# Two-layer trunk: top-k latent attention, gated delta rule, squared-ReLU MLPs

A Trainium2 kernel in Tile, and a series of changes to it. Each change is traced through the code, then its result is given.

The kernel runs 1024 tokens as two halves of 512 columns, with the 1024 features spread over eight tiles of 128 partitions. Weights stream through `Ring` buffers: `prefetch` loads a chunk into `raw` by DMA, ScalarE copies its high part, GpSimd forms the remainder, and `mm3` multiplies the parts in three matmuls per tile. Generators such as `topk`, `attend` and the MLP fill are stepped in turn, so that the search and the attention are interleaved with dense matmuls. RMS scales come from matmuls of squares with `self.ones`, which leave one sum per token in PSUM. Tile derives the semaphores and the slot waits from the order in which the code writes and reads each tile.

## The inputs

The reference program's inputs, by name, type and shape:

~~~text
x: float32 [1, 1024, 1024]
mix_norm: float32 [2, 1024]
mlp_norm: float32 [2, 1024]
w_ff1: float32 [2, 1024, 4096]
w_ff2: float32 [2, 4096, 1024]
ev_w_in: float32 [1, 1024, 1736]
ev_kv_norm: float32 [1, 128]
ev_w_uk: float32 [1, 128, 64]
ev_w_uv: float32 [1, 128, 64]
ev_pool_w: float32 [1, 4, 128, 128]
ev_pool_scale: float32 [1, 512]
ev_w_out: float32 [1, 1024, 1024]
od_w_in: float32 [1, 1024, 4112]
od_conv_w: float32 [1, 4, 3072]
od_a_log: float32 [1, 8]
od_dt_bias: float32 [1, 8]
od_o_norm: float32 [1, 128]
od_w_out: float32 [1, 1024, 1024]
final_norm: float32 [1024]
~~~

## The kernel

This version passes the check below. Parts that the changes do not touch are left out, as marked.

~~~python
from collections import deque
from contextlib import ExitStack, nullcontext
from itertools import chain
import numpy as np
import concourse.bass as bass
import concourse.tile as tile
from concourse import mybir
from concourse._compat import with_exitstack
F32 = mybir.dt.float32
F32R = mybir.dt.float32r
BF16 = mybir.dt.bfloat16
I32 = mybir.dt.int32
U32 = mybir.dt.uint32
U16 = mybir.dt.uint16
AF = mybir.ActivationFunctionType
OP = mybir.AluOpType
P = 128
D = 1024
L = 1024
HL = 512
KT = D // P
NH = 8
EPS = 1e-6
NEG = -1e30
FF = 4096
T_COLS, T_ROWS = 5.6, 1.4
TOPK = 256
LEVELS = (2, 4, 8, 16, 32, 64)
STAGGER = 8
FILL = (5.6, 4.7)
BANKS = {"even": {"g": 2, "o": 1, "s": 1, "t": 4}, "odd": {"g": 2, "o": 1, "d": 2, "t": 3}}
C_ID, C_ALL = 0, P
C_SWAP, C_CAUS = 0, P
C_WSEL = 3 * P
C_CNT = C_WSEL + 8
C_EVEN = C_CNT + 64
C_TRI, C_DM, C_LM, C_M1, C_I32, C_LV = 0, P, 2 * P, 3 * P, 3 * P + 32, 3 * P + 64
C_ODD = C_LV + 16 * 4
R_MIX = 0
R_MLP = 16
R_FIN = 32
R_PSC = 40
R_KVN = 44
R_ON = 45
R_CONV = 46
R_ALOG = R_CONV + 96
R_DT = R_ALOG + 8
R_N = R_DT + 8
def const_tables():
    i = np.arange(P)
    a, b = i[:, None], i[None, :]
    c = np.zeros((P, C_ALL), np.float32)
    c[:, C_ID:C_ID + P] = a == b
    e = np.zeros((P, C_EVEN), np.float32)
    e[:, C_SWAP:C_SWAP + P] = a == (b ^ 32)
    e[:, C_CAUS + P:C_CAUS + 2 * P] = np.where(b <= a, 0.0, NEG)
    for h in range(8):
        e[64 + h, C_WSEL + h] = 1.0
    for g, w in enumerate((2, 4, 8, 16)):
        e[:, C_CNT + 16 * g:C_CNT + 16 * (g + 1)] = 1.0 / np.minimum(np.arange(16) + 1, w).astype(np.float32)
    o = np.zeros((P, C_ODD), np.float32)
    o[:, C_TRI:C_TRI + P] = a <= b
    o[:, C_DM:C_DM + P] = np.where(b >= a, 0.0, NEG)
    o[:, C_LM:C_LM + P] = np.where(b < a, 0.0, -NEG)
    at, cols = a % 32, np.arange(32)[None, :]
    o[:, C_M1:C_M1 + 32] = -((at % 2 == 1) & (cols == at - 1)).astype(np.float32)
    o[:, C_I32:C_I32 + 32] = at == cols
    for n, lv in enumerate(LEVELS[:4]):
        odd = cols[(cols // lv) % 2 == 1][None, :]
        o[:, C_LV + 16 * n:C_LV + 16 * (n + 1)] = (at // (2 * lv) == odd // (2 * lv)) & ((at // lv) % 2 == 0)
    r = np.arange(40)[:, None]
    sel = (r % 32 == np.arange(8)[None, :]).astype(np.float32)
    return {"ca": c, "ce": e, "co": o, "cs": sel}
def rope_table():
    inv = np.float32(10000.0) ** (-np.arange(0, 64, 2, dtype=np.float32) / np.float32(64))
    ang = np.arange(L, dtype=np.float32)[:, None] * inv[None, :].astype(np.float32)
    p = np.arange(P)
    cos = np.cos(ang).T[p % 32]
    sin = np.sin(ang).T[p % 32] * np.where((p % 64) < 32, -1.0, 1.0).astype(np.float32)[:, None]
    t = np.stack([cos, sin], axis=1).astype(np.float32)
    return np.ascontiguousarray(t.reshape(P, 2, 2, HL).transpose(2, 0, 1, 3).reshape(2, P, 2 * HL))
KEYS = ["ckv", "kiwi"] + [("qi", p) for p in range(4)]
EVEN_A = KEYS + [("u", 0), ("u", 1), ("u", 2), ("q", 0), ("u", 3), ("q", 1), ("q", 2), ("q", 3)]
EVEN_B = KEYS + [("u", p) for p in range(4)] + [("q", p) for p in range(4)]
HELD = 2
BESIDE = (4.0, 2.6, 2.8, 9.0, 3.0)
class Ring:
    def __init__(self, pool, name, n, cols, usual=None):
        self.pool, self.name, self.n, self.cols, self.usual = pool, name, n, cols, usual or cols
        self.count, self.loads = 0, deque([0] * max(1, n // 2), maxlen=max(1, n // 2))
    def get(self, dtype=F32, cols=None):
        c = cols or self.usual
        self.count += 1
        assert c * mybir.dt.size(dtype) <= 4 * self.cols
        return self.pool.tile([P, c], dtype, name=self.name, tag=self.name, bufs=self.n)
    def parts(self):
        return self.get(F32R)
class Trunk:
    def __init__(self, ctx, tc, I, out):
        self.tc, self.nc, self.I, self.out = tc, tc.nc, I, out
        nc = self.nc
        self.stack = ctx
        cp = self.pool("consts")
        self.sm = self.pool("small", 2)
        nc.scalar.preload_act_table_set("exp_and_others")
        self.ca = cp.tile([P, C_ALL], F32, name="ca")
        self.prm = cp.tile([P, R_N], F32, name="prm")
        self.ident, self.ones = self.ca[:, C_ID:C_ID + P], cp.tile([P, 2], F32, name="ones")
        nc.gpsimd.memset(self.ones, 1.0)
        wp = self.pool("weights")
        self.W, self.WM, self.raw = Ring(wp, "w", 2, 512), Ring(wp, "wm", 4, 512), Ring(wp, "raw", 4, 512)
        mp = self.pool("common")
        self.X, self.Y, self.T = Ring(mp, "x", 8, 1024), Ring(mp, "y", 4, 1024), Ring(mp, "temps", 5, 528, 512)
        self.H = [Ring(mp, f"h{n}", 8, 512) for n in range(2)]
        self.act, self.acts, self.searching = self.Y, deque(maxlen=3), True
        self.background, self.masked, self.pace, self.solo = [], {0, 1}, 3, False
    def pool(self, name, bufs=1, stack=None, side=None):
        return (stack or self.stack).enter_context(
            self.tc.tile_pool(name=name, bufs=bufs, side=side, reuse_waits="tile"))
    def c(self, at, n=P):
        return self.cx[:, at:at + n]
    def banks(self, name, stack):
        self.n_banks = BANKS[name]
        self.ps = stack.enter_context(self.tc.tile_pool(name=f"psum {name}", bufs=1, space=bass.MemoryType.PSUM,
                                                        reuse_waits="tile"))
    def bank(self, tag="t"):
        tag = tag if tag in self.n_banks else "t"
        return self.ps.tile([P, 512], F32, name=f"ps_{tag}", tag=tag, bufs=self.n_banks[tag])
    def small(self, n, name, bufs=2):
        return self.sm.tile([P, n], F32, name=name, tag=name, bufs=bufs)
    def copy(self, out, in_):
        self.nc.scalar.activation(out, in_, AF.Copy)
    def rest(self, lo, full, hi, pool=True):
        eng = self.nc.gpsimd if pool else self.nc.vector
        eng.tensor_tensor(lo, full, hi.bitcast(F32), op=OP.subtract)
    def split(self, out, full, pool=True):
        self.copy(out[:, 0:512], full)
        self.rest(out[:, 512:1024], full, out[:, 0:512], pool)
    def plan(self, **streams):
        self.queue = {n: deque(t) for n, t in streams.items()}
        self.ready = {n: deque() for n in streams}
        self.rings, self.ahead, self.loaded = {}, {}, 0
        for n in streams:
            self.room(n, self.WM if n == "m" else self.W)
    def room(self, st, *rings, ahead=None):
        self.rings[st] = rings
        self.ahead[st] = sum(r.n // 2 for r in set(rings)) - 1 if ahead is None else ahead
    def prefetch(self, st, n):
        nc = self.nc
        while self.queue[st] and len(self.ready[st]) < n:
            key, src, cols = self.queue[st].popleft()
            rings = self.rings[st]
            ring = min(rings, key=lambda r: r.loads[0])
            self.loaded += 1
            ring.loads.append(self.loaded)
            hi, lo = ring.get(F32R)[:, :cols], ring.get(F32R)[:, :cols]
            full = self.raw.get()[:, :cols]
            nc.sync.dma_start(full, src)
            self.copy(hi, full)
            self.rest(lo, full, hi)
            self.ready[st].append((key, hi, lo, ring))
    def chunk(self, key, st="a"):
        self.prefetch(st, 1)
        k, hi, lo, _ = self.ready[st].popleft()
        assert k == key, (k, key)
        self.prefetch(st, self.ahead[st])
        return hi, lo
    def columns(self, key, st="a", cols=P):
        for n in range(2):
            yield [t.rearrange("p (k c) -> p k c", k=KT // 2) for t in self.chunk((key, n), st)]
    def last_matmul(self):
        return next(i for i in reversed(self.nc.cur_bb.bb.instructions) if i.engine == mybir.EngineType.PE)
    def tick(self, n=1):
        for _ in range(n):
            for g in list(self.background):
                if self.step_background(g) is self:
                    self.background.remove(g)
    def step_background(self, g):
        with self.tc.high_priority(offset=50) if self.searching else nullcontext():
            return next(g, self)
    def drain(self):
        while self.background:
            self.tick()
    def mm3(self, ps, wh, wl, xh, xl, start, stop):
        mm = self.nc.tensor.matmul
        mm(ps, wh, xh, start=start, stop=False)
        mm(ps, wh, xl, start=False, stop=False)
        mm(ps, wl, xh, start=False, stop=stop)
    def project(self, key, x, cols=P, tag="g", st="a"):
        ps = self.bank(tag)
        for n, w in enumerate(self.columns(key, st, cols)):
            for j in range(KT // 2):
                k = n * KT // 2 + j
                self.mm3(ps[:cols], w[0][:, j], w[1][:, j], x[k][:, 0:512], x[k][:, 512:1024], k == 0, k == KT - 1)
        self.tick(self.pace)
        return ps
    def rsqrt(self, m, n, out=None):
        v = self.nc.vector
        y = self.small(n, "rs_y") if out is None else out
        t = self.small(n, "rs_t")
        v.tensor_scalar(t.bitcast(I32), m.bitcast(I32), 1, None, op0=OP.logical_shift_right)
        v.tensor_scalar(y.bitcast(I32), t.bitcast(I32), -1, 0x5F3759DF, op0=OP.mult, op1=OP.add)
        for _ in range(3):
            v.scalar_tensor_tensor(t, y, -0.5, y, op0=OP.mult, op1=OP.mult)
            v.tensor_tensor(t, t, m, op=OP.mult)
            v.scalar_tensor_tensor(y, t, 1.5, y, op0=OP.add, op1=OP.mult)
        return y
    def over_partitions(self, cols):
        ps = self.bank()
        for c in range(4):
            self.nc.tensor.transpose(ps[:, c * P:(c + 1) * P], cols[:, c:c + 1].to_broadcast([P, P]), self.ident)
        return ps
    def rstd(self, sq, n):
        return self.over_partitions(self.rstd_cols(sq, n))
    def rstd_cols(self, sq, n, out=None):
        ps = self.bank()
        self.add_columns(ps, sq, True, True)
        return self.rstd_of(ps, n, out)
    def add_columns(self, ps, sq, start, stop):
        for c in range(4):
            self.nc.tensor.matmul(ps[:, 2 * c:2 * c + 2], sq[:, c * P:(c + 1) * P], self.ones[:, 0:2],
                                  start=start and c == 0, stop=stop and c == 3)
    def summed_squares(self, h):
        ps = self.bank()
        for k, t in enumerate(h):
            sq = self.T.get()
            self.nc.scalar.activation(sq, t, AF.Square)
            self.add_columns(ps, sq, k == 0, k == KT - 1)
        return ps
    def rstd_of(self, ps, n, out=None):
        nc = self.nc
        m = self.small(4, "rs_m")
        nc.vector.tensor_scalar(m, ps[:, :8].rearrange("p (c x) -> p c x", x=2)[:, :, 0], 1.0 / n, EPS,
                                op0=OP.mult, op1=OP.add)
        return self.rsqrt(m, 4, out)
    def norm_scale(self, h, sums=False):
        if sums:
            return self.over_partitions(self.rstd_of(self.summed_squares(h), D))
        return self.rstd(self.squares(h), D)
    def squares(self, h):
        acc = None
        for t in h:
            acc = self.add_square(acc, t)
        return acc
    def add_square(self, acc, t):
        sq = self.T.get()
        self.nc.scalar.activation(sq, t, AF.Square)
        if acc is None:
            return sq
        self.nc.vector.tensor_tensor(acc, acc, sq, op=OP.add)
        return acc
    def norm(self, h, gain, ring=None):
        return self.normed(h, gain, self.norm_scale(h, True), ring)
    def normed(self, h, gain, r, ring=None):
        x = []
        for k in range(KT):
            f = self.T.get()
            self.nc.vector.scalar_tensor_tensor(f, h[k], self.prm[:, gain + k:gain + k + 1], r, op0=OP.mult, op1=OP.mult)
            s = (ring or self.X).parts()
            self.split(s, f, k % 2 == 0)
            x.append(s)
        return x
    def rotate(self, p, ps2, s, p_in_psum=False):
        nc = self.nc
        cos, sin = self.ropes[s][:, 0:512], self.ropes[s][:, 512:1024]
        t1, r = self.T.get(), self.T.get()
        (nc.vector if p_in_psum else nc.gpsimd).tensor_tensor(t1, p, cos, op=OP.mult)
        nc.vector.tensor_tensor(r, ps2, sin, op=OP.mult)
        nc.vector.tensor_tensor(r, r, t1, op=OP.add)
        return r
    def key_stacks(self, r, ring):
        s = ring.parts()
        self.split(s, r, False)
        return s
    def query_stacks(self, p, s, ring):
        nc = self.nc
        r = self.rotate(*p, s)
        q = ring.parts()
        a, b = q[:, 0:512], q[:, 512:1024]
        self.copy(a[0:64], r[0:64])
        self.copy(b[64:128], r[64:128])
        eng = nc.vector if s else nc.gpsimd
        eng.tensor_tensor(a[64:128], r[0:64], a[0:64].bitcast(F32), op=OP.subtract)
        eng.tensor_tensor(b[0:64], r[64:128], b[64:128].bitcast(F32), op=OP.subtract)
        return q
    def scores(self, q, j, keys, n, i):
        out = []
        for c in range(i // 4 + 1):
            w = min(512, (i + 1) * P - c * 512)
            ps = self.bank()
            lhs = q[:, n * 512 + j * P:n * 512 + (j + 1) * P]
            for v in range(2):
                self.nc.tensor.matmul(ps[:, :w], lhs, keys[c][:, v * 512:v * 512 + w], start=v == 0, stop=v == 1)
            out.append((c * 512, w, ps))
        return out
    def gained(self, h, k, x):
        nc, gain = self.nc, self.prm[:, R_MIX + k:R_MIX + k + 1]
        t = self.X.parts()
        nc.scalar.activation(t[:, 0:512], h[k], AF.Copy, scale=gain)
        nc.vector.scalar_tensor_tensor(t[:, 512:1024], h[k], gain, t[:, 0:512].bitcast(F32), op0=OP.mult, op1=OP.subtract)
        x.append(t)
    def even_scales(self, ps):
        r = self.rstd_of(ps, D, self.small(4, "even_r"))
        n8 = self.small(4, "even_n8")
        self.nc.vector.tensor_scalar(n8, r, -0.125, None, op0=OP.mult)
        r8 = self.small(4, "even_r8")
        self.nc.vector.tensor_scalar(r8, r, 0.125, None, op0=OP.mult)
        self.scales.append((r, n8, r8))
    def even_first(self):
        nc = self.nc
        nc.sync.dma_start(self.prm, self.I["prm"])
        h, x = [self.H[0].get() for _ in range(KT)], []
        self.h[0] = h
        load = lambda k: nc.sync.dma_start(h[k], self.I["xt"][k * P:(k + 1) * P, 0:HL])
        load(0)
        keys, ws = (("ckv", P), ("kiwi", 72)), [[], []]
        pss = [self.bank("g") for _ in keys]
        sums = self.bank()
        for k in range(KT):
            if k < 4:
                self.prefetch("a", k + 1)
                t, n = self.ready["a"][k], k // 2
                ws[n].append([w.rearrange("p (k c) -> p k c", k=KT // 2) for w in t[1:3]])
            if k + 1 < KT:
                load(k + 1)
            if k == 3:
                nc.sync.dma_start(self.ca, self.I["ca"])
            if k == KT - 2:
                nc.sync.dma_start(self.cx, self.I["ce"])
            self.gained(h, k, x)
            sq = self.T.get()
            nc.scalar.activation(sq, h[k], AF.Square)
            self.add_columns(sums, sq, k == 0, k == KT - 1)
            for n in range(2):
                for kk in range(k + 1) if (n, k) == (1, 3) else () if n and k < 3 else (k,):
                    w, j = ws[n][kk // 4], kk % 4
                    self.mm3(pss[n][:keys[n][1]], w[0][:, j], w[1][:, j], x[kk][:, 0:512],
                             x[kk][:, 512:1024], kk == 0, kk == KT - 1)
        for key, _ in keys:
            for n in range(2):
                self.chunk((key, n))
        self.even_scales(sums)
        pss.append(self.project(EVEN_A[2], x, tag="t"))
        self.copy(self.rb, self.over_partitions(self.scales[0][0]))
        return x, pss
    def even_second(self):
        nc = self.nc
        hs = []
        for k in range(0, KT, 2):
            t = self.PB.get().rearrange("p (k t) -> p k t", k=2)
            nc.sync.dma_start(t, self.I["xt"][k * P:(k + 2) * P, HL:L].rearrange("(k p) t -> p k t", k=2))
            hs += [t[:, 0], t[:, 1]]
        self.even_scales(self.summed_squares(hs))
        return hs
    def even_latent(self, s, ps):
        nc = self.nc
        sq, cf = self.T.get(), self.A.get()
        nc.vector.tensor_tensor(cf, ps, self.rb, op=OP.mult)
        nc.scalar.activation(sq, cf, AF.Square)
        yield
        rope = self.RO.get()
        nc.sync.dma_start(rope, self.I["rope"][s])
        self.ropes.append(rope)
        y = self.rstd_cols(sq, P)
        yield
        r = self.over_partitions(y)
        nc.vector.scalar_tensor_tensor(cf, cf, self.prm[:, R_KVN:R_KVN + 1], r, op0=OP.mult, op1=OP.mult)
        yield
        p1, p2 = self.bank(), self.bank()
        nc.tensor.matmul(p1, self.wkv[:, 0:128], cf, start=True, stop=True)
        nc.tensor.matmul(p2, self.wkv[:, 128:256], cf, start=True, stop=True)
        self.kst.append(self.key_stacks(self.rotate(p1, p2, s, True), self.KS))
        pv = self.bank()
        for j in range(4):
            nc.tensor.matmul(pv[:, j * 64:(j + 1) * 64], cf[:, j * P:(j + 1) * P], self.wkv[:, 256:320],
                             start=True, stop=True)
        va = self.VA.get()
        self.copy(va, pv[:, :256])
        self.vau.append(va)
    def even_index_keys(self, s, ps):
        nc = self.nc
# ... lines 382 to 384 left out
        p1, p2 = self.bank(), self.bank()
        for ps, w in ((p1, self.ident), (p2, self.c(C_SWAP))):
            for at in (0, 64):
                nc.tensor.matmul(ps[at:at + 64], w[:64, 0:64], kw[:64], start=True, stop=True)
# ... lines 389 to 398 left out
    def swapped(self, ps, raw=False):
        pc = ps
        if not raw:
            pc = self.A.get()
            self.copy(pc, ps)
        ps2 = self.A.get()
        for at in range(0, P, 32):
            self.nc.sync.dma_start(ps2[at:at + 32], pc[at ^ 32:(at ^ 32) + 32])
        return pc, ps2
    def even_index(self, s, p, ps):
        pc = self.swapped(ps)
        yield
        self.qis.append(self.query_stacks(pc, s, self.Y))
        if s == 0:
            yield
            for _ in self.index_scores(s, p):
                pass
    def index_scores(self, s, p):
# ... lines 417 to 442 left out
        if p == 3:
            self.drain()
            self.background.append(self.topk((4, 5, 6, 7), 2) if s else self.topk((2, 3), 1))
            self.pace = 0 if s else 3
    def even_kept(self, s, key, ps):
        raw = self.H[1].get()
        self.copy(raw, ps)
        self.kept.append((key, raw))
        yield
    def even_query(self, s, p, ps):
        pc = self.swapped(ps, s == 1)
        yield
        self.qs[s].append(self.query_stacks(pc, s, self.Q))
    def even_pool(self, s, g, ps):
# ... lines 457 to 477 left out
        if s == 0:
            nc.vector.tensor_tensor(pl[:, 0:16], cur[:, 16:32], self.c(C_CNT + 16 * g, 16), op=OP.mult)
            nc.vector.tensor_tensor(pl[:, 0:16], pl[:, 0:16], u[:, 16:32], op=OP.subtract)
        pp = self.Y.parts()
# ... lines 482 to 489 left out
        nc.scalar.activation(pl, py, AF.Copy, scale=self.prm[:, R_PSC + g:R_PSC + g + 1])
        self.yb[s].append(pl)
    def even_steps(self, s, x, keys, first=()):
        first = deque(first)
        late = {"ckv": self.even_latent, "kiwi": self.even_index_keys, "qi": self.even_index, "u": self.even_pool,
                "q": self.even_query}
        for key in keys:
            name, *n = [key] if isinstance(key, str) else key
            ps = first.popleft() if first else self.project(key, x, 72 if name == "kiwi" else P)
            g = self.even_kept(s, key, ps) if s and name in "uq" else late[name](s, *n, ps)
            next(g)
            self.step_late()
            self.late.append(g)
            yield
    def step_late(self):
        for g in list(self.late):
            if next(g, self) is self:
                self.late.remove(g)
    def topk(self, blocks, nv):
        nc = self.nc
        v = nc.vector
        G = len(blocks)
        small = lambda name: self.small(G, f"tk{G}_{name}", bufs=1)
        cnt, sg, cand, t1, t2, most = (small(n) for n in ("cnt", "sg", "cand", "t1", "t2", "most"))
        state = self.bank("s")
        cur, keep, top = (state[:, n * G:(n + 1) * G] for n in range(3))
        junk, junk2 = self.JK.get(BF16, 1024), self.JK.get(BF16, 1024)
        size = [(i + 1) * P for i in blocks]
        sc = [self.score[i][:, :n] for i, n in zip(blocks, size)]
        mask = [self.mask[i] for i in blocks]
        col = lambda t, g: t[:, g:g + 1]
        def count(g, th, op, of=None):
            v.tensor_scalar(junk[:, :size[g]], sc[g] if of is None else of, th, 0.0, op0=op, op1=OP.add,
                            accum_out=col(cnt, g))
        def halves(g):
            return sc[g].bitcast(U16).rearrange("p (n two) -> p n two", two=2)
        def turn(g):
            v.tensor_scalar(sc[g], sc[g], col(sg, g), None, op0=OP.mult)
        self.searching = True
        for g in range(G):
            count(g, 0.0, OP.is_ge)
            v.tensor_scalar(col(keep, g), col(cnt, g), TOPK - 0.5, None, op0=OP.is_ge)
            v.tensor_scalar(col(sg, g), col(keep, g), 2.0, -1.0, op0=OP.mult, op1=OP.add)
            v.tensor_scalar(col(most, g), col(keep, g), size[g] - 2.0 * TOPK + 1, TOPK - 0.5, op0=OP.mult, op1=OP.add)
            if g < nv:
                v.tensor_copy(col(top, g), col(most, g))
            else:
                v.tensor_scalar(col(top, g), col(most, g), 2.0, -float(size[g]), op0=OP.mult, op1=OP.add)
            turn(g)
            if g < nv:
                v.tensor_copy(mask[g].bitcast(U16), halves(g)[:, :, 1])
            yield
        v.memset(cur, 0.0)
        for b in range(30, -1, -1):
            v.tensor_scalar(cand.bitcast(I32), cur.bitcast(I32), 1 << b, None, op0=OP.bitwise_or)
            for g in range(nv, G):
                nc.scalar.activation(junk2[:, :size[g]], sc[g], AF.Sign, bias=col(cand, g), scale=-1.0,
                                     accum_out=col(cnt, g))
            for g in range(nv):
                if b == 15:
# ... lines 550 to 574 left out
        for g in range(G):
# ... lines 576 to 587 left out
            self.masked.add(blocks[g])
    def probs(self, i, par, q, ring, total):
        nc = self.nc
        nk = i + 1
# ... lines 592 to 606 left out
    def values(self, i, prs, out):
        nc = self.nc
        nk = i + 1
        for at in range(0, nk, 4):
# ... lines 611 to 621 left out
            for kb in range(n):
                va = self.vau[at // 4][:, kb * 64:(kb + 1) * 64]
                for par in range(2):
                    nc.tensor.matmul(out[par * 64:(par + 1) * 64], va, pts[par][:, kb * P:(kb + 1) * P],
                                     start=at + kb == 0, stop=at + kb == nk - 1)
    def attend(self, blocks, qs, ring, ya):
        nc = self.nc
        units = [(p, i) for p in range(4) for i in blocks]
        ready, at = deque(), {}
        for unit in units + [None]:
            if unit:
                p, i = unit
                while i not in self.masked or len(qs) <= p:
                    yield
                if p not in at:
                    at[p] = self.bank("o"), self.small(8, "sums", bufs=3), None
                n, prs = i % 4, []
                for par in range(2):
                    prs.append(self.probs(i, par, qs[p], ring, at[p][1][:, 2 * n + par:2 * n + par + 1]))
                    yield
                ready.append((*unit, n, prs))
                if n == 3:
                    at[p] = *at[p][:2], self.T.get()
                    nc.vector.reciprocal(at[p][1], at[p][1])
                    bc = at[p][2].rearrange("p (n c) -> p n c", n=8), at[p][1][:, :, None].to_broadcast([P, 8, 64])
                    self.copy(*bc)
            if unit is None or len(ready) > 1:
                p, i, n, prs = ready.popleft()
                po, _, f = at[p]
                self.values(i, prs, po[:, n * P:(n + 1) * P])
                if n == 3:
                    rc = self.bank()
                    for c in range(4):
                        nc.tensor.transpose(rc[:, c * P:(c + 1) * P], f[:, c * P:(c + 1) * P], self.ident)
                    self.copy(f, rc)
                    nc.vector.tensor_tensor(f, po, f, op=OP.mult)
                    y = self.Q.parts()
                    self.split(y, f)
                    ya.append(y)
    def even_out(self, s, ya, yb, ring):
        nc = self.nc
        y = []
        for b in yb:
            t = ring.parts()
            self.split(t, b)
            y.append(t)
        yield
        y = ya + y
        for m in range(KT):
            if s == 0:
                h = self.h[0][m]
            else:
                h = self.h[1][m] = self.H[1].get()
                nc.sync.dma_start(h, self.I["xt"][m * P:(m + 1) * P, HL:L])
            ps = self.bank("g")
            for n, w in enumerate(self.columns(("eo", m))):
                for j in range(KT // 2):
                    k = (KT // 2 * n + j + KT // 2) % KT
                    self.mm3(ps, w[0][:, j], w[1][:, j], y[k][:, 0:512], y[k][:, 512:1024], n + j == 0,
                             n == 1 and j == KT // 2 - 1)
            nc.vector.tensor_tensor(h, ps, h, op=OP.add)
            yield
    def squared(self, ps):
        nc = self.nc
        r, y = self.T.get(), self.act.parts()
        self.acts.append(self.act)
        with self.tc.high_priority(offset=100):
            nc.scalar.activation(r, ps, AF.Relu)
            nc.scalar.activation(y[:, 0:512], r, AF.Square)
            nc.vector.scalar_tensor_tensor(ps, ps, 0.0, r, op0=OP.max, op1=OP.mult)
            self.rest(y[:, 512:1024], ps, y[:, 0:512], False)
        return y
    def accumulate(self, key, st, a, s, chunks=range(4)):
        nc = self.nc
        for c in chunks:
# ... lines 697 to 704 left out
    def mlp_order(self):
        for g in range(FF // 256 + 1):
            for n in range(2):
                yield (g if g < FF // 256 else None), n, g - 1, (2 * n, 2 * n + 1)
# ... lines 709 to 722 left out
    def mlp_units(self, l):
        out = []
        for g, n, before, chunks in self.mlp_order():
            if g is not None:
                out += [((("f1", l, 2 * g + n), c), self.I["w1"][l, 2 * g + n][:, c * 512:(c + 1) * 512], 512)
                        for c in range(2)]
            if before >= 0:
                out += [((("f2", l, before), c), self.I["w2"][l, before, c], 512) for c in chunks]
        return out
    def silu(self, y):
        t = self.T.get()
        self.nc.scalar.activation(t, y, AF.Tanh)
        self.nc.vector.scalar_tensor_tensor(y, t, 1.0, y, op0=OP.add, op1=OP.mult)
# ... lines 736 to 800 left out
    def odd_head(self, s, h, q, k, v, z, G, ys):
        nc = self.nc
        ve, te, ac = nc.vector, nc.tensor, nc.scalar
        C, O = self.C, self.O
# ... lines 805 to 911 left out
        S = self.state[:, h * P:(h + 1) * P]
# ... lines 913 to 949 left out
    def odd_heads(self, x, fills):
# ... lines 951 to 953 left out
        def project(i):
            s, h = seq[i]
            if h == 0 and s == 1:
                x[s] = self.norm(self.h[s], R_MIX + 8)
                yield
            t = []
            for n in range(4):
                while self.live == self.Q.n:
                    yield
                t.append(self.odd_project(s, h, n, x[s]))
                yield
                if h == 0 and n == 1:
                    G[s] = self.odd_gates(x[s], self.grow)
                    yield
            qkvz[i] = t
        def output(s, h):
            for _ in range(5):
                yield
            a = [ys.pop((s, h - 1 + n)) for n in range(2)]
            yield from self.accumulate(("oo", s, h // 2), "o", a, s)
            written[s] += 1
        def head(i):
            s, h = seq[i]
            yield from self.odd_head(s, h, *qkvz.pop(i), G[s], ys)
            if h % 2:
                outs.append(output(s, h))
        def step(gen):
            return next(gen, self) is not self
# ... lines 982 to 988 left out
        while done < len(seq) or outs:
# ... lines 990 to 1016 left out
            if ahead and not step(ahead):
                ahead = None
        self.room("m", self.WM)
        while any(t[3] is not self.WM for t in self.ready["m"]):
            next(fill)
        return fill
    def odd_units(self):
        I = self.I
        seq = [(s, h) for s in range(2) for h in range(NH)]
        return ([((("oi", s, h, n), c), I["woi"][n * 8 + h][:, c * 512:(c + 1) * 512], 512)
                 for s, h in seq for n in range(4) for c in range(2)],
                [((("oo", s, p), c), I["woo"][p, c], 512) for s in range(2) for p in range(NH // 2) for c in range(4)])
    def even_units(self):
        I = self.I
        halves = lambda k, src, n: [((k, c), src[:, c * n:(c + 1) * n], n) for c in range(2)]
        u = {k: halves(k, I["wei"][n], 512) for k, n in [("ckv", 4)] + [(("qi", p), 5 + p) for p in range(4)]
             + [(("u", p), 9 + p) for p in range(4)] + [(("q", p), p) for p in range(4)]}
        u.update({"kiwi": halves("kiwi", I["wkw"], 288), "pool": [(("pool", 0), I["wpool"], 512)]})
        out = []
        for m in range(KT):
            t = halves(("eo", m), I["weo"][m], 512)
            out += [(t[1 - n][0][:1] + (n,), *t[1 - n][1:]) for n in range(2)]
        first = EVEN_A.copy()
        first.insert(first.index(("u", 0)) + 3, "pool")
        units = lambda keys: list(chain(*(u[k] for k in keys)))
        return units(first + EVEN_B[:-HELD]) + out + units(EVEN_B[-HELD:] + ["pool"]) + out
    def even(self):
        nc, I = self.nc, self.I
        take = lambda g, n=1: [next(g, None) for _ in range(n)]
        with ExitStack() as st:
            ep = self.pool("even", stack=st, side="left")
            self.mask = {i: ep.tile([P, (i + 1) * P], BF16, name=f"mask{i}") for i in range(2, KT)}
            self.KS, self.VA = Ring(ep, "keys", 2, 1024), Ring(ep, "values", 2, 256)
            self.Q, self.A = Ring(ep, "q", 4, 1024), Ring(ep, "at", 4, 512)
            self.PB, self.rb = Ring(ep, "probs", 4, 1024), ep.tile([P, 512], F32, name="rb")
            self.W2 = Ring(ep, "w2", 2, 512)
            self.room("a", self.W, self.WM, self.W2)
            self.kst, self.vau, self.kis, self.ropes = [], [], [], []
            st2 = st.enter_context(ExitStack())
            tp = self.pool("topk", stack=st2, side="right")
            self.JK = Ring(tp, "junk", 2, 512)
            self.score = {i: tp.tile([P, (i + 1) * P], F32, name=f"score{i}") for i in range(4, KT)}
            ya, self.yb, self.qs, self.wis, self.late = [], [[], []], [[], []], [], []
            with ExitStack() as st3:
                pp = self.pool("even project", stack=st3, side="right")
                self.cx = pp.tile([P, C_EVEN], F32, name="ce")
                self.uhist = pp.tile([P, 64], F32, name="uhist")
                self.KI, self.RO = Ring(pp, "ki", 2, 1024), Ring(pp, "rope", 1, 1024)
                self.wkv, self.YB = pp.tile([P, 320], F32, name="wkv"), Ring(pp, "yb", 4, 512)
# ... lines 1066 to 1068 left out
                for n, _ in enumerate(self.even_steps(0, x, EVEN_A, first)):
                    if n == 7:
                        hs = self.even_second()
                x = []
                for k in range(KT):
                    self.gained(hs, k, x)
                self.copy(self.rb, self.over_partitions(self.scales[1][0]))
                att = self.attend(range(4), self.qs[0], self.PB, ya)
                for _ in self.even_steps(1, x, EVEN_B[:-HELD]):
                    take(att, 3)
                for _ in att:
                    self.step_late()
                self.room("a", self.W, self.W2)
                acc, done = None, 0
                for _ in self.even_out(0, ya, self.yb[0], self.PB):
                    if done:
                        acc = self.add_square(acc, self.h[0][done - 1])
                    done += 1
                r = self.over_partitions(self.rstd_cols(acc, D))
# ... lines 1088 to 1091 left out
                fill, due = self.mlp_half(0, 0, x0), 0.0
                def beside(us):
                    nonlocal due
                    due += us
                    while due > 0:
                        due -= next(fill)
                for p in range(4):
                    for _ in self.index_scores(1, p):
                        beside(BESIDE[0])
                for (name, n), raw in self.kept:
                    g = {"u": self.even_pool, "q": self.even_query}[name](1, n, raw)
                    next(g)
                    self.step_late()
                    self.late.append(g)
                    beside(BESIDE[1])
                    self.tick(1)
                while self.late:
                    beside(BESIDE[1])
                    self.tick(1)
                    self.step_late()
            wp = self.pool("early", stack=st, side="left")
            self.room("m", self.WM, Ring(wp, "wme", 4, 512))
            while self.background:
                beside(BESIDE[1] if self.searching else BESIDE[3])
                self.tick(1)
            beside(BESIDE[3])
            st2.close()
            with ExitStack() as st2:
                pb = Ring(self.pool("attend1", stack=st2, side="right"), "probs1", 4, 1024)
                ya = []
                att = self.attend(range(4, 8), self.qs[1], pb, ya)
                for _ in range(8):
                    with self.tc.issue_after(self.last_matmul()):
                        next(att)
                    beside(BESIDE[4])
                for _ in att:
                    beside(BESIDE[2])
            for n, _ in enumerate(self.even_out(1, ya, self.yb[1], self.Y)):
                if n == KT - 1:
                    self.room("a", self.W)
            self.room("m", self.WM)
            self.act = self.Y
            while self.pending or self.PB in self.acts or any(t[3] is not self.WM for t in self.ready["m"]):
                next(fill)
        return fill
    def odd(self, x, fills):
        nc, I = self.nc, self.I
        with ExitStack() as st:
            op = self.pool("odd", stack=st)
            self.Q, self.C, self.C2 = Ring(op, "qkvz", 10, 512), Ring(op, "delta", 3, 512), Ring(op, "dy", 2, 256)
            self.YH = [Ring(op, "yh", 1, 1024), self.Y]
            self.O = {n: Ring(op, n, 2, 512) for n in ("kd", "vb", "at", "lm")}
            self.O.update({n: Ring(op, n, 2, 128) for n in ("xtc", "xxc")})
            self.room("m", self.WM)
            more = Ring(op, "wo", 4, 512)
            self.room("a", self.W, more, ahead=1)
            self.room("o", more, ahead=0)
            self.O["vn"] = Ring(op, "vn", 3, 128)
            self.xx, self.xt = [op.tile([P, 512], F32, name=f"xx{k}") for k in range(2)], op.tile([P, 512], F32, name="xt")
            for t in self.xx + [self.xt]:
                nc.gpsimd.memset(t, 0.0)
            self.cx = op.tile([P, C_ODD], F32, name="co")
            nc.sync.dma_start(self.cx, I["co"])
            self.ealog = op.tile([P, 8], F32, name="ealog")
# ... lines 1156 to 1158 left out
            self.wba_h, self.wba_l = (op.tile([P, 128], F32R, name=f"wba{n}") for n in range(2))
            self.copy(self.wba_h, wr)
            self.rest(self.wba_l, wr, self.wba_h)
            self.conv = op.tile([P, 96], F32, name="conv")
            nc.vector.tensor_scalar(self.conv, self.prm[:, R_CONV:R_CONV + 96], 0.5, None, op0=OP.mult)
            self.chist = op.tile([P, 72], F32, name="chist")
            self.state = op.tile([P, 1024], F32, name="state")
            self.grow = op.tile([40, 512], F32R, name="grow")
            self.sel = op.tile([40, 8], F32R, name="sel")
# ... lines 1168 to 1172 left out
    def finish(self, s):
        nc = self.nc
        r = self.norm_scale(self.h[s], s == 1)
        for k in range(KT):
            o = self.T.get()
            nc.vector.scalar_tensor_tensor(o, self.h[s][k], self.prm[:, R_FIN + k:R_FIN + k + 1], r,
                                           op0=OP.mult, op1=OP.mult)
            nc.sync.dma_start(self.out[k * P:(k + 1) * P, s * HL:(s + 1) * HL], o)
    def alone(self, fill, name, after):
        with ExitStack() as st:
            self.room("m", self.WM, Ring(self.pool(name, stack=st), f"wm {name}", 6, 512))
            self.solo = True
            while len(self.queue["m"]) > after + 8:
                next(fill)
            self.room("m", self.WM)
            for _ in fill:
                pass
            self.solo = False
    def run(self):
# ... lines 1192 to 1199 left out
        XB = Ring(self.pool("second"), "xb", 8, 1024)
# ... lines 1201 to 1215 left out
    def tiles(w):
        k, n = w.shape
        return c(w.reshape(k // P, P, n // P, P).transpose(2, 1, 0, 3).reshape(n // P, P, k))
    def rows(w, n):
        return c(w.reshape(KT, P, n).transpose(1, 0, 2).reshape(P, KT * n))
    def pairs(w):
        return c(w.reshape(-1, 2, P, 4, 256).transpose(0, 3, 2, 1, 4).reshape(-1, 4, P, 512))
# ... lines 1223 to 1237 left out
@with_exitstack
def trunk(ctx: ExitStack, tc: tile.TileContext, I, out):
    Trunk(ctx, tc, I, out).run()
def kernel(**inputs):
# ... lines 1242 to 1245 left out
    for name, a in layouts(**{k: np.asarray(v) for k, v in inputs.items()}).items():
        arrays[f"in_{name}_dram"] = a
        I[name] = nc.dram_tensor(f"in_{name}_dram", a.shape, mybir.dt.from_np(a.dtype), kind="ExternalInput").ap()
    out = nc.dram_tensor("out_0_dram", (D, L), F32, kind="ExternalOutput").ap()
# ... lines 1250 to 1254 left out
~~~

## The check

Each version is built for the chip and then run in the instruction-level simulator with its race detector on. The run must end, and the outputs must be finite and agree with the reference within bounds. A version can fail by a data race (a PSUM bank conflict among them), a semaphore race, a deadlock, NaN or inf, wrong values, a read of memory that it has not written, or a refusal by the build. The simulator fills memory that was never written with NaN and refuses most reads of bytes that still belong to an earlier tile. Tile gives a tile its slot at its first write; tiles of one tag take their slots in the order in which the code first writes them, while other ready work may be reordered; a deadlock over slots is found when the kernel is built.

## Change 1, to the kernel above

~~~diff
--- before.py
+++ after.py
@@ -28,7 +28,7 @@
 LEVELS = (2, 4, 8, 16, 32, 64)
 STAGGER = 8
 FILL = (5.6, 4.7)
-BANKS = {"even": {"g": 2, "o": 1, "s": 1, "t": 4}, "odd": {"g": 2, "o": 1, "d": 2, "t": 3}}
+BANKS = {"even": {"g": 2, "o": 1, "t": 5}, "odd": {"g": 2, "o": 1, "d": 2, "t": 3}}
 C_ID, C_ALL = 0, P
 C_SWAP, C_CAUS = 0, P
 C_WSEL = 3 * P
@@ -510,9 +510,8 @@
         v = nc.vector
         G = len(blocks)
         small = lambda name: self.small(G, f"tk{G}_{name}", bufs=1)
-        cnt, sg, cand, t1, t2, most = (small(n) for n in ("cnt", "sg", "cand", "t1", "t2", "most"))
-        state = self.bank("s")
-        cur, keep, top = (state[:, n * G:(n + 1) * G] for n in range(3))
+        cnt, sg, cur, cand, keep, t1, t2, most, top = (
+            small(n) for n in ("cnt", "sg", "cur", "cand", "keep", "t1", "t2", "most", "top"))
         junk, junk2 = self.JK.get(BF16, 1024), self.JK.get(BF16, 1024)
         size = [(i + 1) * P for i in blocks]
         sc = [self.score[i][:, :n] for i, n in zip(blocks, size)]
~~~

The change moves the search state `cur`, `keep` and `top` of `topk` from a PSUM bank into single-buffered `small` tiles and gives that bank to tag `t`. Two things are to be checked: whether every column of the three tiles is written before it is read and stays its search's own, and whether the even phase's tags still fit PSUM's eight banks with no caller relying on `s`.

`topk` takes `cur`, `keep` and `top` once per call, each with `bufs=1` under a tag `f"tk{G}_{name}"`. The first `for g in range(G):` loop writes `col(keep, g)` ahead of the lines that read it, and one arm of `if g < nv:` or its `else` writes `col(top, g)`, so all 2 or all 4 columns are covered. `v.memset(cur, 0.0)` stands before the bit loop, whose first line reads `cur`. One search has G = 2 and the other G = 4, so their tags differ, and `self.drain()` ends the first search before the second is appended. Every column is written before it is read and has one owner.

A tile from `bank` holds 512 F32 values, 2048 bytes, which is one bank by the Trainium skill's PSUM page; that page counts eight. The even entry asks for 2 + 1 + 5 = 8. The call `self.bank("s")` is gone, and `tag = tag if tag in self.n_banks else "t"` sends any tag missing from the table to `t`. The tags fit, and no request depends on `s`.

Verdict: it passes the check.

Result: the version passed the check.

## Change 2, on top of change 1

~~~diff
--- before.py
+++ after.py
@@ -29,7 +29,8 @@
 STAGGER = 8
 FILL = (5.6, 4.7)
 BANKS = {"even": {"g": 2, "o": 1, "t": 5}, "odd": {"g": 2, "o": 1, "d": 2, "t": 3}}
-C_ID, C_ALL = 0, P
+C_ID, C_ONE = 0, P
+C_ALL = P + 2
 C_SWAP, C_CAUS = 0, P
 C_WSEL = 3 * P
 C_CNT = C_WSEL + 8
@@ -83,11 +84,11 @@
 EVEN_A = KEYS + [("u", 0), ("u", 1), ("u", 2), ("q", 0), ("u", 3), ("q", 1), ("q", 2), ("q", 3)]
 EVEN_B = KEYS + [("u", p) for p in range(4)] + [("q", p) for p in range(4)]
 HELD = 2
-BESIDE = (4.0, 2.6, 2.8, 9.0, 3.0)
+BESIDE = (4.0, 2.6, 3.2, 5.0)
 class Ring:
     def __init__(self, pool, name, n, cols, usual=None):
         self.pool, self.name, self.n, self.cols, self.usual = pool, name, n, cols, usual or cols
-        self.count, self.loads = 0, deque([0] * max(1, n // 2), maxlen=max(1, n // 2))
+        self.count = 0
     def get(self, dtype=F32, cols=None):
         c = cols or self.usual
         self.count += 1
@@ -105,8 +106,7 @@
         nc.scalar.preload_act_table_set("exp_and_others")
         self.ca = cp.tile([P, C_ALL], F32, name="ca")
         self.prm = cp.tile([P, R_N], F32, name="prm")
-        self.ident, self.ones = self.ca[:, C_ID:C_ID + P], cp.tile([P, 2], F32, name="ones")
-        nc.gpsimd.memset(self.ones, 1.0)
+        self.ident, self.ones = self.ca[:, C_ID:C_ID + P], self.ca[:, C_ONE:C_ONE + 2]
         wp = self.pool("weights")
         self.W, self.WM, self.raw = Ring(wp, "w", 2, 512), Ring(wp, "wm", 4, 512), Ring(wp, "raw", 4, 512)
         mp = self.pool("common")
@@ -139,7 +139,7 @@
     def plan(self, **streams):
         self.queue = {n: deque(t) for n, t in streams.items()}
         self.ready = {n: deque() for n in streams}
-        self.rings, self.ahead, self.loaded = {}, {}, 0
+        self.rings, self.ahead, self.loaded = {}, {}, dict.fromkeys(streams, 0)
         for n in streams:
             self.room(n, self.WM if n == "m" else self.W)
     def room(self, st, *rings, ahead=None):
@@ -150,9 +150,8 @@
         while self.queue[st] and len(self.ready[st]) < n:
             key, src, cols = self.queue[st].popleft()
             rings = self.rings[st]
-            ring = min(rings, key=lambda r: r.loads[0])
-            self.loaded += 1
-            ring.loads.append(self.loaded)
+            ring = rings[self.loaded[st] % len(rings)]
+            self.loaded[st] += 1
             hi, lo = ring.get(F32R)[:, :cols], ring.get(F32R)[:, :cols]
             full = self.raw.get()[:, :cols]
             nc.sync.dma_start(full, src)
@@ -219,7 +218,7 @@
     def add_columns(self, ps, sq, start, stop):
         for c in range(4):
             self.nc.tensor.matmul(ps[:, 2 * c:2 * c + 2], sq[:, c * P:(c + 1) * P], self.ones[:, 0:2],
-                                  start=start and c == 0, stop=stop and c == 3)
+                                  start=start, stop=stop)
     def summed_squares(self, h):
         ps = self.bank()
         for k, t in enumerate(h):
@@ -1049,7 +1048,7 @@
             self.Q, self.A = Ring(ep, "q", 4, 1024), Ring(ep, "at", 4, 512)
             self.PB, self.rb = Ring(ep, "probs", 4, 1024), ep.tile([P, 512], F32, name="rb")
             self.W2 = Ring(ep, "w2", 2, 512)
-            self.room("a", self.W, self.WM, self.W2)
+            self.room("a", self.W, self.WM, self.W2, self.WM)
             self.kst, self.vau, self.kis, self.ropes = [], [], [], []
             st2 = st.enter_context(ExitStack())
             tp = self.pool("topk", stack=st2, side="right")
@@ -1119,10 +1118,8 @@
                 pb = Ring(self.pool("attend1", stack=st2, side="right"), "probs1", 4, 1024)
                 ya = []
                 att = self.attend(range(4, 8), self.qs[1], pb, ya)
-                for _ in range(8):
-                    with self.tc.issue_after(self.last_matmul()):
-                        next(att)
-                    beside(BESIDE[4])
+                with self.tc.issue_after(self.last_matmul()):
+                    next(att)
                 for _ in att:
                     beside(BESIDE[2])
             for n, _ in enumerate(self.even_out(1, ya, self.yb[1], self.Y)):
~~~

The change takes `self.ones` from `self.ca`, sets `start` and `stop` on each matmul of `add_columns`, picks weight rings in rotation, and shortens the `issue_after` stretch. Two things are to be checked: whether the columns behind `self.ones` hold 1.0 whenever `add_columns` reads them, and whether all four column pairs of `ps` keep their partial sums across the calls that accumulate into one bank.

`const_tables` zeroes `c` and sets only `c[:, C_ID:C_ID + P]`, so the `C_ONE` columns hold 0.0; `even_first` also reads them at k = 0, 1, 2, ahead of the load at `if k == 3:`. In `add_columns` four matmuls now start in one bank, and by the Trainium skill's PSUM page each start clears the whole bank's written bits, so pairs 0 to 2 lose their first term. Both places are faults, but slots are settled while the kernel is built, before any matmul executes.

Number the chunks of stream `a` from 0: `KEYS` takes 0–11, `u` 0–2 take 12–17, `pool` is 18, `("q", 0)` takes 19–20 and `("u", 3)` takes 21–22. Over four entries, 18 % 4 and 22 % 4 are both 2: `self.W2`, two slots, one `hi` and one `lo`.

`even_units` queues one `pool` chunk for four groups, so that pair lives until group 3 has read it. Group 3 needs the projection of `("u", 3)`, which needs chunk 22, which waits for `pool`'s two slots. The circle is closed, and `raw`, `x` and `rope` stall behind it.

Verdict: it deadlocks.

Result: the version deadlocked.

~~~text
DeadlockException: Deadlock detected!
Tile x_1308 (needed by I-1309, InstActivation from kernel.py::298) is waiting for a slot of tag 'x' (without tag= or offset=, a tile's tag is its name) of pool 'common' (bufs=8); all of that tag's slots are held by x_116, x_135, x_154, x_174, x_199, x_215, x_232, x_247.
Tile rope_1484 (needed by I-1485, InstDMACopy from kernel.py::361) is waiting for a slot of tag 'rope' (without tag= or offset=, a tile's tag is its name) of pool 'even project' (bufs=1); all of that tag's slots are held by rope_349.
Tile w2_954 (needed by I-958, InstActivation from kernel.py::132) is waiting for a slot of tag 'w2' (without tag= or offset=, a tile's tag is its name) of pool 'even' (bufs=2); all of that tag's slots are held by w2_727, w2_728.
[cut]
~~~

## Change 3, to the kernel above

~~~diff
--- before.py
+++ after.py
@@ -315,7 +315,7 @@
         load(0)
         keys, ws = (("ckv", P), ("kiwi", 72)), [[], []]
         pss = [self.bank("g") for _ in keys]
-        sums = self.bank()
+        acc = self.T.get()
         for k in range(KT):
             if k < 4:
                 self.prefetch("a", k + 1)
@@ -323,14 +323,14 @@
                 ws[n].append([w.rearrange("p (k c) -> p k c", k=KT // 2) for w in t[1:3]])
             if k + 1 < KT:
                 load(k + 1)
-            if k == 3:
+            if k == KT - 2:
                 nc.sync.dma_start(self.ca, self.I["ca"])
-            if k == KT - 2:
                 nc.sync.dma_start(self.cx, self.I["ce"])
             self.gained(h, k, x)
-            sq = self.T.get()
+            sq = self.T.get() if k else acc
             nc.scalar.activation(sq, h[k], AF.Square)
-            self.add_columns(sums, sq, k == 0, k == KT - 1)
+            if k:
+                nc.vector.tensor_tensor(acc, acc, sq, op=OP.add)
             for n in range(2):
                 for kk in range(k + 1) if (n, k) == (1, 3) else () if n and k < 3 else (k,):
                     w, j = ws[n][kk // 4], kk % 4
@@ -339,7 +339,7 @@
         for key, _ in keys:
             for n in range(2):
                 self.chunk((key, n))
-        self.even_scales(sums)
+        self.even_scales(acc)
         pss.append(self.project(EVEN_A[2], x, tag="t"))
         self.copy(self.rb, self.over_partitions(self.scales[0][0]))
         return x, pss
@@ -350,7 +350,7 @@
             t = self.PB.get().rearrange("p (k t) -> p k t", k=2)
             nc.sync.dma_start(t, self.I["xt"][k * P:(k + 2) * P, HL:L].rearrange("(k p) t -> p k t", k=2))
             hs += [t[:, 0], t[:, 1]]
-        self.even_scales(self.summed_squares(hs))
+        self.even_scales(self.squares(hs))
         return hs
     def even_latent(self, s, ps):
         nc = self.nc
~~~

The change sums the squares elementwise in SBUF, in `acc` for `even_first` and through `squares` for `even_second`, passes the result to `even_scales`, and loads `ca` later. Two things are to be checked: whether `acc` keeps its slot of `self.T` while the later `sq` tiles pass through, and whether what `even_scales` hands to `rstd_of` holds per-token sums over all partitions in the columns read there.

`acc = self.T.get()` takes one of the five slots of `self.T`, and at k = 0 `sq = self.T.get() if k else acc` makes the Square activation write it. Each of the seven later `sq` tiles is last read by the `tensor_tensor` of its own trip, so they turn over in the other four slots. `add_square` does the same for `squares`. `acc` keeps its slot, and at [p, t] it holds the sum of the eight squares of features p, 128 + p and so on.

`rstd_of` reads `ps[:, :8]` and keeps columns 0, 2, 4 and 6. `add_columns` made those columns: its matmul with `self.ones` sums 128 partitions and leaves token 128c + p on partition p, in columns 2c and 2c + 1. `even_scales` hands its argument straight to `rstd_of`, and no matmul is left on either path. Partition p therefore gets eight squares of tokens 0, 2, 4 and 6, where 1024 squares of tokens p, 128 + p, 256 + p and 384 + p belong, still divided by `D`. The scales `r`, `n8` and `r8` are wrong in both halves, and so are the output values.

Verdict: it gives wrong values.

Result: the version gave wrong values.

~~~text
output 0 (1, 1024, 1024): relative error 1.071e+00 (under 2e-2 is asked for); farthest at (0, 31, 425): 30.200084686279297 for -14.682806015014648
~~~

## Change 4, on top of change 1

~~~diff
--- before.py
+++ after.py
@@ -29,7 +29,8 @@
 STAGGER = 8
 FILL = (5.6, 4.7)
 BANKS = {"even": {"g": 2, "o": 1, "t": 5}, "odd": {"g": 2, "o": 1, "d": 2, "t": 3}}
-C_ID, C_ALL = 0, P
+C_ID, C_ONE = 0, P
+C_ALL = P + 2
 C_SWAP, C_CAUS = 0, P
 C_WSEL = 3 * P
 C_CNT = C_WSEL + 8
@@ -83,7 +84,7 @@
 EVEN_A = KEYS + [("u", 0), ("u", 1), ("u", 2), ("q", 0), ("u", 3), ("q", 1), ("q", 2), ("q", 3)]
 EVEN_B = KEYS + [("u", p) for p in range(4)] + [("q", p) for p in range(4)]
 HELD = 2
-BESIDE = (4.0, 2.6, 2.8, 9.0, 3.0)
+BESIDE = (4.0, 2.6, 3.2, 5.0)
 class Ring:
     def __init__(self, pool, name, n, cols, usual=None):
         self.pool, self.name, self.n, self.cols, self.usual = pool, name, n, cols, usual or cols
@@ -105,8 +106,7 @@
         nc.scalar.preload_act_table_set("exp_and_others")
         self.ca = cp.tile([P, C_ALL], F32, name="ca")
         self.prm = cp.tile([P, R_N], F32, name="prm")
-        self.ident, self.ones = self.ca[:, C_ID:C_ID + P], cp.tile([P, 2], F32, name="ones")
-        nc.gpsimd.memset(self.ones, 1.0)
+        self.ident, self.ones = self.ca[:, C_ID:C_ID + P], self.ca[:, C_ONE:C_ONE + 2]
         wp = self.pool("weights")
         self.W, self.WM, self.raw = Ring(wp, "w", 2, 512), Ring(wp, "wm", 4, 512), Ring(wp, "raw", 4, 512)
         mp = self.pool("common")
@@ -219,7 +219,7 @@
     def add_columns(self, ps, sq, start, stop):
         for c in range(4):
             self.nc.tensor.matmul(ps[:, 2 * c:2 * c + 2], sq[:, c * P:(c + 1) * P], self.ones[:, 0:2],
-                                  start=start and c == 0, stop=stop and c == 3)
+                                  start=start, stop=stop)
     def summed_squares(self, h):
         ps = self.bank()
         for k, t in enumerate(h):
@@ -1119,10 +1119,8 @@
                 pb = Ring(self.pool("attend1", stack=st2, side="right"), "probs1", 4, 1024)
                 ya = []
                 att = self.attend(range(4, 8), self.qs[1], pb, ya)
-                for _ in range(8):
-                    with self.tc.issue_after(self.last_matmul()):
-                        next(att)
-                    beside(BESIDE[4])
+                with self.tc.issue_after(self.last_matmul()):
+                    next(att)
                 for _ in att:
                     beside(BESIDE[2])
             for n, _ in enumerate(self.even_out(1, ya, self.yb[1], self.Y)):
~~~

The change takes `self.ones` from two new columns of `self.ca`, sets `start` and `stop` on every matmul of `add_columns`, and keeps `issue_after` for one step of `att` with new `BESIDE` budgets. Two things are to be checked: whether each column pair of `ps` accumulates over all `KT` calls of `summed_squares`, and whether `self.ones` reads as 1.0 at every `add_columns`, the first included.

`summed_squares` calls `add_columns` eight times into one bank, with start true at k = 0. All four matmuls of that call now carry `start=start`. The Trainium skill's PSUM page states that such a matmul clears the written bits of the whole 2 KiB bank on the quadrants it writes, so after c = 3 only the last pair has its bits set. At k = 1 pairs 0, 1 and 2 overwrite, and 128 of 1024 squares vanish for three quarters of the tokens. This place is a fault.

`self.ones` is now `self.ca[:, C_ONE:C_ONE + 2]`, and the memset is gone. `even_first` calls `self.add_columns(sums, sq, k == 0, k == KT - 1)` in every trip, while `nc.sync.dma_start(self.ca, self.I["ca"])` stands under `if k == 3:`. The calls at k = 0, 1 and 2 make twelve matmuls that read `ca` before any line writes it. The very first, with c = 0, already does so; the flag fault needs the c = 1 matmul after it. The load would bring 0.0 too, since `const_tables` leaves the new columns zero. The first sum reads unwritten memory.

Verdict: it reads memory that it has not written, or goes out of bounds.

Result: the version read memory that it had not written, or went out of bounds.

~~~text
RuntimeError: Attempt to read data for sbuf tensor ca_62 (id: 6) accessed memory that's uninitialized
~~~

## Change 5, on top of change 1

~~~diff
--- before.py
+++ after.py
@@ -29,7 +29,8 @@
 STAGGER = 8
 FILL = (5.6, 4.7)
 BANKS = {"even": {"g": 2, "o": 1, "t": 5}, "odd": {"g": 2, "o": 1, "d": 2, "t": 3}}
-C_ID, C_ALL = 0, P
+C_ID, C_ONE = 0, P
+C_ALL = P + 2
 C_SWAP, C_CAUS = 0, P
 C_WSEL = 3 * P
 C_CNT = C_WSEL + 8
@@ -51,6 +52,7 @@
     a, b = i[:, None], i[None, :]
     c = np.zeros((P, C_ALL), np.float32)
     c[:, C_ID:C_ID + P] = a == b
+    c[:, C_ONE:C_ONE + 2] = 1.0
     e = np.zeros((P, C_EVEN), np.float32)
     e[:, C_SWAP:C_SWAP + P] = a == (b ^ 32)
     e[:, C_CAUS + P:C_CAUS + 2 * P] = np.where(b <= a, 0.0, NEG)
@@ -83,11 +85,11 @@
 EVEN_A = KEYS + [("u", 0), ("u", 1), ("u", 2), ("q", 0), ("u", 3), ("q", 1), ("q", 2), ("q", 3)]
 EVEN_B = KEYS + [("u", p) for p in range(4)] + [("q", p) for p in range(4)]
 HELD = 2
-BESIDE = (4.0, 2.6, 2.8, 9.0, 3.0)
+BESIDE = (4.0, 2.6, 3.2, 5.0)
 class Ring:
     def __init__(self, pool, name, n, cols, usual=None):
         self.pool, self.name, self.n, self.cols, self.usual = pool, name, n, cols, usual or cols
-        self.count, self.loads = 0, deque([0] * max(1, n // 2), maxlen=max(1, n // 2))
+        self.count = 0
     def get(self, dtype=F32, cols=None):
         c = cols or self.usual
         self.count += 1
@@ -105,8 +107,7 @@
         nc.scalar.preload_act_table_set("exp_and_others")
         self.ca = cp.tile([P, C_ALL], F32, name="ca")
         self.prm = cp.tile([P, R_N], F32, name="prm")
-        self.ident, self.ones = self.ca[:, C_ID:C_ID + P], cp.tile([P, 2], F32, name="ones")
-        nc.gpsimd.memset(self.ones, 1.0)
+        self.ident, self.ones = self.ca[:, C_ID:C_ID + P], self.ca[:, C_ONE:C_ONE + 2]
         wp = self.pool("weights")
         self.W, self.WM, self.raw = Ring(wp, "w", 2, 512), Ring(wp, "wm", 4, 512), Ring(wp, "raw", 4, 512)
         mp = self.pool("common")
@@ -139,7 +140,7 @@
     def plan(self, **streams):
         self.queue = {n: deque(t) for n, t in streams.items()}
         self.ready = {n: deque() for n in streams}
-        self.rings, self.ahead, self.loaded = {}, {}, 0
+        self.rings, self.ahead, self.loaded = {}, {}, dict.fromkeys(streams, 0)
         for n in streams:
             self.room(n, self.WM if n == "m" else self.W)
     def room(self, st, *rings, ahead=None):
@@ -150,9 +151,8 @@
         while self.queue[st] and len(self.ready[st]) < n:
             key, src, cols = self.queue[st].popleft()
             rings = self.rings[st]
-            ring = min(rings, key=lambda r: r.loads[0])
-            self.loaded += 1
-            ring.loads.append(self.loaded)
+            ring = rings[self.loaded[st] % len(rings)]
+            self.loaded[st] += 1
             hi, lo = ring.get(F32R)[:, :cols], ring.get(F32R)[:, :cols]
             full = self.raw.get()[:, :cols]
             nc.sync.dma_start(full, src)
@@ -1119,10 +1119,8 @@
                 pb = Ring(self.pool("attend1", stack=st2, side="right"), "probs1", 4, 1024)
                 ya = []
                 att = self.attend(range(4, 8), self.qs[1], pb, ya)
-                for _ in range(8):
-                    with self.tc.issue_after(self.last_matmul()):
-                        next(att)
-                    beside(BESIDE[4])
+                with self.tc.issue_after(self.last_matmul()):
+                    next(att)
                 for _ in att:
                     beside(BESIDE[2])
             for n, _ in enumerate(self.even_out(1, ya, self.yb[1], self.Y)):
~~~

The change places the ones in `ca`, lets `prefetch` take its rings in rotation, and keeps `issue_after` for one step of `att` with new `BESIDE` budgets. Two things are to be checked: whether every `hi` and `lo` tile can get its slot in the ring that `self.loaded[st]` selects, and whether the DMA that fills `self.ca` precedes every read of `self.ones`, those in `even_first` included.

`prefetch` takes `rings[self.loaded[st] % len(rings)]`, and stream `a` has three rings: `self.W` with 2 slots, `self.WM` with 4 and `self.W2` with 2. Each chunk takes one `hi` and one `lo`. Counted from 0, `KEYS` fills chunks 0–11, `u` 0–2 fill 12–17, `pool` is 18, `("q", 0)` fills 19–20 and `("u", 3)` fills 21–22. Both 18 % 3 and 21 % 3 are 0, so `pool` and the first half of `("u", 3)` go to `self.W`.

`even_units` queues a single `pool` chunk of 512 columns for the four groups, so both slots of `self.W` stay taken until group 3 has used it. Group 3 waits for the projection of `("u", 3)`, that for chunk 21, and chunk 21 for those two slots. Nothing in the circle can move, and `x`, whose eight tiles this projection reads, stays full.

The load of `self.ca` stands under `if k == 3:`, while `add_columns` reads `self.ones` at k = 0, 1 and 2. That is a second fault, but it needs a running kernel, and the build already stops over slots.

Verdict: it deadlocks.

Result: the version deadlocked.

~~~text
DeadlockException: Deadlock detected!
Tile x_1308 (needed by I-1309, InstActivation from kernel.py::299) is waiting for a slot of tag 'x' (without tag= or offset=, a tile's tag is its name) of pool 'common' (bufs=8); all of that tag's slots are held by x_116, x_135, x_154, x_174, x_199, x_215, x_232, x_247.
Tile rope_1484 (needed by I-1485, InstDMACopy from kernel.py::362) is waiting for a slot of tag 'rope' (without tag= or offset=, a tile's tag is its name) of pool 'even project' (bufs=1); all of that tag's slots are held by rope_349.
Tile w_942 (needed by I-946, InstActivation from kernel.py::133) is waiting for a slot of tag 'w' (without tag= or offset=, a tile's tag is its name) of pool 'weights' (bufs=2); all of that tag's slots are held by w_727, w_728.
[cut]
~~~

## Change 6, on top of change 1

This one passes the check and is taken as given; later changes start from it.

~~~diff
--- before.py
+++ after.py
@@ -83,7 +83,7 @@
 EVEN_A = KEYS + [("u", 0), ("u", 1), ("u", 2), ("q", 0), ("u", 3), ("q", 1), ("q", 2), ("q", 3)]
 EVEN_B = KEYS + [("u", p) for p in range(4)] + [("q", p) for p in range(4)]
 HELD = 2
-BESIDE = (4.0, 2.6, 2.8, 9.0, 3.0)
+BESIDE = (4.0, 2.6, 3.2, 5.0)
 class Ring:
     def __init__(self, pool, name, n, cols, usual=None):
         self.pool, self.name, self.n, self.cols, self.usual = pool, name, n, cols, usual or cols
@@ -1119,10 +1119,8 @@
                 pb = Ring(self.pool("attend1", stack=st2, side="right"), "probs1", 4, 1024)
                 ya = []
                 att = self.attend(range(4, 8), self.qs[1], pb, ya)
-                for _ in range(8):
-                    with self.tc.issue_after(self.last_matmul()):
-                        next(att)
-                    beside(BESIDE[4])
+                with self.tc.issue_after(self.last_matmul()):
+                    next(att)
                 for _ in att:
                     beside(BESIDE[2])
             for n, _ in enumerate(self.even_out(1, ya, self.yb[1], self.Y)):
~~~

## Change 7, on top of change 6

~~~diff
--- before.py
+++ after.py
@@ -315,7 +315,7 @@
         load(0)
         keys, ws = (("ckv", P), ("kiwi", 72)), [[], []]
         pss = [self.bank("g") for _ in keys]
-        sums = self.bank()
+        acc = self.T.get()
         for k in range(KT):
             if k < 4:
                 self.prefetch("a", k + 1)
@@ -323,14 +323,14 @@
                 ws[n].append([w.rearrange("p (k c) -> p k c", k=KT // 2) for w in t[1:3]])
             if k + 1 < KT:
                 load(k + 1)
-            if k == 3:
+            if k == KT - 2:
                 nc.sync.dma_start(self.ca, self.I["ca"])
-            if k == KT - 2:
                 nc.sync.dma_start(self.cx, self.I["ce"])
             self.gained(h, k, x)
-            sq = self.T.get()
+            sq = self.T.get() if k else acc
             nc.scalar.activation(sq, h[k], AF.Square)
-            self.add_columns(sums, sq, k == 0, k == KT - 1)
+            if k:
+                nc.vector.tensor_tensor(acc, acc, sq, op=OP.add)
             for n in range(2):
                 for kk in range(k + 1) if (n, k) == (1, 3) else () if n and k < 3 else (k,):
                     w, j = ws[n][kk // 4], kk % 4
@@ -339,7 +339,7 @@
         for key, _ in keys:
             for n in range(2):
                 self.chunk((key, n))
-        self.even_scales(sums)
+        self.even_scales(acc)
         pss.append(self.project(EVEN_A[2], x, tag="t"))
         self.copy(self.rb, self.over_partitions(self.scales[0][0]))
         return x, pss
~~~

The change makes `even_first` add its squares elementwise into `acc`, a tile of `self.T`, passes `acc` to `even_scales`, and loads `ca` at `k == KT - 2`. Two things are to be checked: whether both callers of `even_scales` supply the partition sums in the layout that `rstd_of` reads from `ps[:, :8]`, and whether `acc` keeps its slot while seven further `sq` tiles pass through `self.T`.

`even_scales` passes its argument unchanged to `rstd_of`, which takes columns 0, 2, 4 and 6 of `ps[:, :8]` as token sums. `even_second` still supplies `self.summed_squares(hs)`: eight calls of `add_columns`, whose matmuls with `self.ones` sum over the 128 partitions and put token 128c + p on partition p at column 2c. `even_first` supplies `acc`, whose column t is token t itself and whose partition p holds only the sum of the squares of features p, 128 + p, up to 896 + p. The first half's mean thus has 8 of 1024 terms, divided by `D`, and it comes from tokens 0, 2, 4 and 6 on every partition. `r`, `n8` and `r8` in `self.scales[0]` are wrong for all 512 tokens of that half.

`acc` is written first at k = 0 through `sq = self.T.get() if k else acc` and last read in `rstd_of`, so it holds one of the five slots of `self.T`. The seven later `sq` tiles each end at their own `tensor_tensor` and share the other four. The slots hold; the kernel runs to its end with wrong scales and wrong values.

Verdict: it gives wrong values.

Result: the version gave wrong values.

~~~text
output 0 (1, 1024, 1024): relative error 9.620e-01 (under 2e-2 is asked for); farthest at (0, 31, 425): 30.200084686279297 for -14.682806015014648
~~~
